# A change to a kernel

A Trainium2 kernel in Tile for eight cores. Each change is traced through the code before it is run; then its result is given, and at the end why.

## The inputs

From the reference program:

~~~python
D_MODEL = 1024
BATCH = 1
SEQ = 512
DEPTH = 2
LRU_WIDTH = D_MODEL
LRU_BLOCKS = 8
LRU_BLOCK = LRU_WIDTH // LRU_BLOCKS
CONV_WIDTH = 4
LRU_C = 8.0
FOX_HEADS = 16
FOX_HEAD_DIM = D_MODEL // FOX_HEADS
FOX_WIDTH = FOX_HEADS * FOX_HEAD_DIM
FOX_BLOCK = 128
MLSTM_HEADS = 8
MLSTM_HEAD_DIM = D_MODEL // MLSTM_HEADS
MLSTM_WIDTH = MLSTM_HEADS * MLSTM_HEAD_DIM
MLSTM_CHUNK = 64
N_BRANCHES = 3
PEER_HEADS = 8
PEER_TOPK = 16
N_KEYS = 128
N_EXPERTS = N_KEYS * N_KEYS
PEER_QDIM = 256
PEER_HALF = PEER_QDIM // 2
PEER_BLOCK = 64
NORM_EPS = 1e-6
IN_SIZES = (LRU_WIDTH, 3 * FOX_WIDTH, FOX_HEADS, 3 * MLSTM_WIDTH, 2 * MLSTM_HEADS, MLSTM_WIDTH, N_BRANCHES * D_MODEL)
IN_COLS = LRU_WIDTH + 3 * FOX_WIDTH + FOX_HEADS + 3 * MLSTM_WIDTH + 2 * MLSTM_HEADS + MLSTM_WIDTH + N_BRANCHES * D_MODEL
kernel_name = 'hybrid_rglru_fox_mlstm_peer'
~~~

The reference program's inputs, by name, type and shape, before any split over the cores:

~~~text
x: bfloat16 [1, 512, 1024]
norm1_w: bfloat16 [2, 1024]
w_in: bfloat16 [2, 1024, 11296]
lru_conv_w: bfloat16 [2, 4, 1024]
lru_conv_b: bfloat16 [2, 1024]
lru_wa: bfloat16 [2, 8, 128, 128]
lru_ba: bfloat16 [2, 1024]
lru_wx: bfloat16 [2, 8, 128, 128]
lru_bx: bfloat16 [2, 1024]
lru_lambda: bfloat16 [2, 1024]
fox_fgate_b: bfloat16 [2, 16]
mlstm_igate_b: bfloat16 [2, 8]
mlstm_fgate_b: bfloat16 [2, 8]
mlstm_norm_w: bfloat16 [2, 1024]
merge_gate_b: bfloat16 [2, 3072]
w_br_lru: bfloat16 [2, 1024, 1024]
w_br_fox: bfloat16 [2, 1024, 1024]
w_br_mlstm: bfloat16 [2, 1024, 1024]
w_out: bfloat16 [2, 1024, 1024]
norm2_w: bfloat16 [2, 1024]
peer_wq: bfloat16 [2, 1024, 2048]
peer_subkeys1: bfloat16 [2, 128, 128]
peer_subkeys2: bfloat16 [2, 128, 128]
peer_u: bfloat16 [2, 16384, 1024]
peer_v: bfloat16 [2, 16384, 1024]
final_norm_w: bfloat16 [1024]
~~~

## The kernel

This version passes the check below. Parts that the changes do not touch are left out, as marked.

~~~python
from contextlib import ExitStack
import concourse.bass as bass
from concourse import mybir
from concourse.kernels.custom_comms.mesh import tile_mesh_allgather_device, tile_mesh_alltoall_device
BF = mybir.dt.bfloat16
F16 = mybir.dt.float16
F32 = mybir.dt.float32
U32 = mybir.dt.uint32
ALU = mybir.AluOpType
AF = mybir.ActivationFunctionType
AX = mybir.AxisListType
G8 = [list(range(8))]
EPS = 1e-6
NEG = -3.0e38
C3 = ("core_a", "core_b", "hbm")
def input_shard_spec():
    return {
        "lru_conv_w": (None, None, C3),
        "lru_conv_b": (None, C3),
        "lru_wa": (None, C3, None, None),
        "lru_ba": (None, C3),
        "lru_wx": (None, C3, None, None),
# ... lines 23 to 31 left out
def kernel(tc, ins, outs):
    nc = tc.nc
    V, A, PE, GP, SP = nc.vector, nc.scalar, nc.tensor, nc.gpsimd, nc.sync
    pid = SP.partition_id()
    pidv = V.partition_id()
    NLE, EXPT, GELU = "natural_log_exp_and_others", "exp_and_others", "gelu_apprx_tanh_and_others"
    HF = [slice(0, 32), slice(32, 64)]
# ... lines 39 to 44 left out
    ):
        def mm_ps(name, dt=F32):
            return pp.tile([128, 512 if dt == F32 else 1024], dt, name=name, tag="mm")
        def sm_ps(name, dt=F32):
            return pp.tile([128, 512 if dt == F32 else 1024], dt, name=name, tag="sm")
        BUFS = {"E1": 3, "P": 2, "PT": 2, "Et": 2}
        def tl(name, shape, dt, tag):
            return ap_.tile(list(shape), dt, name=name, tag=tag, bufs=BUFS.get(tag, 1))
        def big(name, shape=(128, 8, 1024), dt=BF):
            return wp.tile(list(shape), dt, name=name, tag="big", bufs=5)
        def after(dma, inst):
            tc.add_manual_dep(dma.ins, inst.ins.name,
                              mybir.DependencyInfo(mybir.DependencyClass.Sync, mybir.DependencyReason.SCHED_ONLY),
                              reason="order")
        def preload(s):
            A.preload_act_table_set(s)
        preload(NLE)
        xin = big("xin", (128, 2, 4, 1024), BF)
        x_sb = xin[:, 0]
# ... lines 64 to 69 left out
        rows = cp.tile([128, 128], BF, name="rows")
# ... lines 71 to 73 left out
        SEG = dict(lru=0, fq=1024, fk=2048, fv=3072, mq=4112, mk=5136, mv=6160, mo=7200,
                   g0=8224, g1=9248, g2=10272)
        WO = {s: i * 128 for i, s in enumerate(("lru", "fq", "fk", "mq", "mk", "mo", "g0", "g1", "g2", "fv", "mv", "g"))}
        def load_win(l, split=False):
            wt = wp.tile([128, 8 * 1568], BF, name=f"win{l}", tag="win")
            wl = ins["w_in"][l].rearrange("(k p) c -> p k c", p=128)
            v = {s: wt[:, 8 * o:8 * o + 1024].rearrange("p (k c) -> p k c", k=8) for s, o in WO.items()}
            vv = wt[:, 8 * WO["fv"]:8 * WO["fv"] + 2048].rearrange("p (k c) -> p k c", k=8)
            v["v"] = vv
            v["fv"], v["mv"] = vv[:, :, 0:128], vv[:, :, 128:256]
            wax = wt[:, 8 * 1536:8 * 1536 + 256].rearrange("p (a c) -> p a c", a=2)
            wgl = cp.tile([128, 8, 32], BF, name=f"wgl{l}", tag="wgl")
            def ld(s):
                return SP.dma_start(out=v[s], in_=wl[:, :, bass.ds(SEG[s] + pid * 128, 128)])
            SP.dma_start(out=wgl[:, :, 0:16], in_=wl[:, :, 4096:4112])
            SP.dma_start(out=wgl[:, :, 16:32], in_=wl[:, :, 7184:7200])
            wg = v["g"]
            V.memset(wg, 0.0)
            for c, off in ((0, bass.ds(2 * pidv, 1)), (32, bass.ds(1 + 2 * pidv, 1)),
                           (64, bass.ds(24 + pidv, 1)), (96, bass.ds(16 + pidv, 1))):
                V.tensor_copy(wg[:, :, c:c + 1], wgl[:, :, off])
            ld("lru")
            ld("fq")
            SP.dma_start(out=wax[:, 0, :], in_=ins["lru_wa"][l, 0])
            SP.dma_start(out=wax[:, 1, :], in_=ins["lru_wx"][l, 0])
            v["wa"], v["wx"] = wax[:, 0, :], wax[:, 1, :]
            segs = ("fk", "fv", "mv", "mq", "mk", "mo", "g0", "g1", "g2") if l else ("fk", "mo", "fv", "mv", "g0", "mq", "mk", "g1", "g2")
            def rest(ss, m=None):
                for s in ss:
                    d = ld(s)
                    if m is not None:
                        after(d, m)
            if split:
                rest(segs[:3])
                return v, lambda m: rest(segs[3:], m)
            rest(segs)
            return v
        w_cur = load_win(0)
        for q, (r, src) in enumerate((
# ... lines 113 to 117 left out
                (54, ins["lru_lambda"][:, :]), (56, ins["mlstm_norm_w"][:, :]))):
            (A if q % 2 == 0 else GP).dma_start(out=rows[r:r + src.shape[0], :], in_=src)
        gbb = cp.tile([128, 2], BF, name="gbb")
        V.memset(gbb[:], 0.0)
# ... lines 122 to 124 left out
        identh = cp.tile([128, 128], F16, name="identh")
        identb = cp.tile([128, 128], BF, name="identb")
# ... lines 127 to 130 left out
        onesb = cp.tile([128, 128], BF, name="onesb")
        V.memset(onesb[:], 1.0)
        maskb = cp.tile([128, 128], F16, name="maskb")
# ... lines 134 to 136 left out
        mask01 = cp.tile([128, 128], F16, name="mask01")
# ... lines 138 to 140 left out
        iota = cp.tile([128, 128], F16, name="iota")
# ... lines 142 to 147 left out
        sel2 = cp.tile([128, 8, 8, 16], F16, name="sel2")
        GP.tensor_copy(sel2[0:64], sel[0:64, 0:8])
        GP.tensor_copy(sel2[64:128], sel[64:128, 8:16])
        self_ = cp.tile([128, 3, 128], F32, name="selrows")
# ... lines 152 to 156 left out
        selcol = cp.tile([128, 2], F32, name="selcol")
# ... lines 158 to 161 left out
        one11 = cp.tile([128, 1], F32, name="one11")
        V.memset(one11[:], 1.0)
        epsc = cp.tile([128, 1], F32, name="epsc")
        V.memset(epsc[:], EPS)
        tiny = cp.tile([128, 1], F32, name="tiny")
        V.memset(tiny[:], 1e-37)
        ones256 = onesb[:, 0:1].broadcast_to([128, 256])
        PTV = (0, 2, 3)
        def bass_pair(t, base):
            return [t[:, base:base + 128], t[:, base + 256:base + 384]]
        ssq = cp.tile([128, 12], F32, name="ssq")
        junk = tl("junk", [128, 2, 1024], BF, "D4")
        def stat(i):
            if i % 2 == 0:
                A.activation(junk[:, 0, :], x_sb[:, i, :], AF.Square, accum_out=ssq[:, i:i + 1])
            else:
                V.tensor_tensor_reduce(junk[:, 1, :], x_sb[:, i, :], x_sb[:, i, :], 1.0, 0.0, ALU.mult, ALU.add,
                                       ssq[:, i:i + 1])
        def scale(i):
            A.activation(ssq[:, 4 + i:5 + i], ssq[:, i:i + 1], AF.Ln, bias=epsc[:], scale=1.0 / 1024)
            A.activation(ssq[:, 8 + i:9 + i], ssq[:, 4 + i:5 + i], AF.Exp, scale=-0.5)
            V.tensor_scalar(xs[:, i, :], x_sb[:, i, :], ssq[:, 8 + i:9 + i], None, ALU.mult)
        stat(0)
        stat(1)
        scale(0)
        stat(2)
        stat(3)
        for i in range(1, 4):
            scale(i)
        cps = sm_ps("cps", BF)
        PE.transpose(cps[:, 0:128], rows[:], identb[:])
        cols = cp.tile([128, 128], F32, name="cols")
        V.tensor_copy(cols[:], cps[:, 0:128])
        n1 = lambda l: cols[:, 8 * l:8 * l + 8]
        n2 = lambda l: cols[:, 16 + 8 * l:24 + 8 * l]
        nf = cols[:, 32:40]
        cw = lambda l, k: cols[:, 40 + 4 * l + k:41 + 4 * l + k]
        cvec = lambda j, l: cols[:, 48 + 2 * j + l:49 + 2 * j + l]
        xnT = tl("xnT0", [128, 8, 512], F16, "xnT")
        tps = [(mm_ps if k % 2 == 0 else sm_ps)("tp", F16) for k in range(8)]
        for i in range(4):
            for k in range(8):
                PE.transpose(tps[k][:, i * 128:(i + 1) * 128], xs[:, i, k * 128:(k + 1) * 128], identh[:])
        for k in range(8):
            if k % 2 == 0:
                V.tensor_scalar(xnT[:, k, :], tps[k][:, 0:512], n1(0)[:, k:k + 1], None, ALU.mult)
            else:
                A.activation(xnT[:, k, :], tps[k][:, 0:512], AF.Copy, scale=n1(0)[:, k:k + 1])
        gb = cp.tile([128, 2], F32, name="gb")
        A.copy(gb[:], gbb[:])
        half = cp.tile([128, 16], F32, name="half")
        V.tensor_scalar(half[:, 0:4], cols[:, 50:54], 0.5, None, ALU.mult)
        V.tensor_scalar(half[:, 4:10], cols[:, 58:64], 0.5, None, ALU.mult)
        V.tensor_scalar(half[:, 10:12], cols[:, 56:58], 0.5, None, ALU.mult)
        hba = lambda l: half[:, l:l + 1]
        hbx = lambda l: half[:, 2 + l:3 + l]
        hgb = lambda l, b: half[:, 4 + 3 * l + b:5 + 3 * l + b]
        hnw = lambda l: half[:, 10 + l:11 + l]
        lamt = cp.tile([128, 12], F32, name="lamt")
        lam = cols[:, 54:56]
        A.activation(lamt[:, 0:2], lam, AF.Abs)
        A.activation(lamt[:, 2:4], lamt[:, 0:2], AF.Exp, scale=-1.0)
        A.activation(lamt[:, 4:6], lamt[:, 2:4], AF.Ln, bias=one11[:])
        V.tensor_scalar(lamt[:, 6:8], lam, -1.0, 0.0, ALU.mult, ALU.max)
        V.tensor_tensor(lamt[:, 8:10], lamt[:, 4:6], lamt[:, 6:8], ALU.add)
        kk = cp.tile([128, 4], F32, name="kk")
        V.tensor_scalar(kk[:, 0:2], lamt[:, 8:10], 4.0, None, ALU.mult)
        V.tensor_scalar(kk[:, 2:4], lamt[:, 8:10], -4.0, None, ALU.mult)
        tsel = cp.tile([128, 16], F32, name="tsel")
        V.tensor_reduce(tsel[:], sel[:, :, :, 0], axis=AX.X, op=ALU.add)
        tselh = cp.tile([128, 16], F16, name="tselh")
        V.tensor_copy(tselh[:], tsel[:])
        hmask = cp.tile([128, 8], F32, name="hmask")
        V.tensor_reduce(hmask[:], sel[:, :, :, 0].rearrange("p t h -> p h t"), axis=AX.X, op=ALU.add)
        xT = cp.tile([128, 8, 64], F32, name="xT")
        def own_x():
            xop = sm_ps("xop", BF)
            for k in range(8):
                PE.transpose(xop[:, k * 64:(k + 1) * 64], xo[:, k * 128:(k + 1) * 128], identb[0:64, 0:64])
            V.tensor_copy(xT[:].rearrange("p k t -> p (k t)"), xop[:, 0:512])
        class Rms:
            def __init__(self, wcol, out, sl=slice(0, 64)):
                self.wcol, self.out, self.sl, self.n = wcol, out, sl, sl.stop - sl.start
            def pre(self, ks=slice(0, 8)):
                n, sl = self.n, self.sl
                if ks.start == 0:
                    self.sq = tl("sq", [128, 8, 64], BF, "mhh")
                    self.xw = tl("xw", [128, 8, 64], F32, "mh")
                A.activation(self.sq[:, ks, 0:n], xT[:, ks, sl], AF.Square)
                V.tensor_tensor(self.xw[:, ks, 0:n], xT[:, ks, sl],
                                self.wcol[:, ks].unsqueeze(2).broadcast_to([128, ks.stop - ks.start, n]), ALU.mult)
            def mm(self):
                n = self.n
                ps = sm_ps("rms")
                for k in range(8):
                    PE.matmul(ps[:, 0:n], lhsT=onesb[:], rhs=self.sq[:, k, 0:n], start=(k == 0), stop=(k == 7))
                rs = tl("rs", [128, 2, 64], F32, "rs")
                A.activation(rs[:, 0, 0:n], ps[:, 0:n], AF.Ln, bias=epsc[:], scale=1.0 / 1024)
                A.activation(rs[:, 1, 0:n], rs[:, 0, 0:n], AF.Exp, scale=-0.5)
                V.tensor_tensor(self.out, self.xw[:, :, 0:n], rs[:, 1:2, 0:n].broadcast_to([128, 8, n]), ALU.mult)
        UT = wp.tile([128, 16, 8, 128], BF, name="UT")
        def load_u(l, i):
            return SP.dma_start(out=UT[:, i].rearrange("p k e -> p (k e)"),
                                in_=ins["peer_u"][l][i * 128:(i + 1) * 128, :])
        class Ustream:
            def __init__(self, end):
                self.i, self.end = 0, end
            def go(self, n):
                for _ in range(n):
                    i = self.i
                    if i >= self.end:
                        return
                    utp = mm_ps("utp", BF)
                    for k in range(8):
                        PE.transpose(utp[:, k * 128:(k + 1) * 128], UT[:, i, k, :], identb[:])
                    (V.tensor_copy if i % 2 == 0 else A.copy)(UT[:, i].rearrange("p k e -> p (k e)"), utp[:])
                    self.i += 1
        class Mixer:
            def __init__(self, l, w, xnT):
                self.l, self.w, self.xnT = l, w, xnT
                self.first = None
                self.scr = big(f"scr{l}", (128, 4096), F32)
                self.grow = self.scr[:, 0:2048].rearrange("p (j t) -> p j t", j=4)
                self.gz = self.grow[:, 1, :]
                self.lr = self.grow
                self.negc = self.scr[:, 2048:3072].rearrange("p (j t) -> p j t", j=2)
                self.Mb = self.scr[:, 3072:3584]
                self.og = self.scr[:, 3584:4096]
                self.zp = tl("zp", [128, 515], F32, "zp")
                V.memset(self.zp[:, 0:3], 0.0)
                self.lrx = tl("lrx", [128, 512], F32, "lrx")
                self.fqT = tl("fqT", [128, 512], F16, "fqT")
                self.fkT = tl("fkT", [128, 512], F16, "fkT")
                self.mqT = tl("mqT", [128, 512], F16, "mqT")
                self.mkT = tl("mkT", [128, 512], F16, "mkT")
                self.vx = tl("vx", [128, 4, 257], F16, "vx")
                V.memset(self.vx[:, :, 256:257], 1.0)
                self.xc = tl("xc", [128, 512], F32, "xc")
                self.xch = tl("xch", [128, 512], F16, "E1")
                self.yb = tl("yb", [128, 4, 128], F16, "E1")
                self.snd = tl("snd", [128, 8, 6, 64], F16, "A8")
                self.fst = tl("fst", [128, 4, 3, 2], F32, "fst")
                self.ss = tl("ss", [128, 2, 512], F32, "D4")
                self.col = tl("col", [128, 4, 5], F32, "col")
                self.Em = tl("Em", [128, 1280], F16, "C4")
                self.mst = tl("mst", [128, 4, 12], F32, "mst")
                self.mh = None
                self.mr = tl("mr", [128, 8], F32, "mr")
                self.mhh = None
                self.P, self.PT, self.sp, self.rp = {}, {}, {}, {}
            def proj(self, seg, h):
                ps = mm_ps("proj")
                for k in range(8):
                    m = PE.matmul(ps[:, 0:256], lhsT=self.w[seg][:, k, :], rhs=self.xnT[:, k, 256 * h:256 * h + 256],
                                  start=(k == 0), stop=(k == 7))
                    if h == 1 and self.first is None:
                        self.first = m
                return ps[:, 0:256]
            def hs(self, h):
                return slice(256 * h, 256 * h + 256)
            def p_lru(self, h):
                A.copy(self.zp[:, 3 + 256 * h:259 + 256 * h], self.proj("lru", h))
            def p_g(self, h):
                A.activation(self.gz[:, self.hs(h)], self.proj("g", h), AF.Identity, bias=gb[:, self.l:self.l + 1])
            def p_fq(self, h):
                A.activation(self.fqT[:, self.hs(h)], self.proj("fq", h), AF.Copy, scale=0.125)
            def p_fk(self, h):
                V.tensor_copy(self.fkT[:, self.hs(h)], self.proj("fk", h))
            def p_mq(self, h):
                A.activation(self.mqT[:, self.hs(h)], self.proj("mq", h), AF.Copy, scale=128.0 ** -0.5)
            def p_mk(self, h):
                V.tensor_copy(self.mkT[:, self.hs(h)], self.proj("mk", h))
            def p_v(self, i):
                vps = mm_ps("vps")
                for k in range(8):
                    PE.matmul(vps[:, 0:256], lhsT=self.xnT[:, k, i * 128:(i + 1) * 128], rhs=self.w["v"][:, k, :],
                              start=(k == 0), stop=(k == 7))
                V.tensor_copy(self.vx[:, i, 0:256], vps[:, 0:256])
            def slot(self, s, h):
                return self.snd[:, :, s, HF[h]]
            def tok(self, apx):
                return apx.rearrange("p (r j) -> p r j", r=8)
            def p_gate(self, b, h):
                A.activation(self.slot(3 + b, h), self.tok(self.proj(f"g{b}", h)), AF.Identity, bias=hgb(self.l, b), scale=0.5)
            def p_og(self, h):
                og = self.og[:, self.hs(h)]
                A.activation(og, self.proj("mo", h), AF.Tanh, scale=0.5)
                V.tensor_scalar(og, og, 1.0, hnw(self.l), ALU.add, ALU.mult)
            def g_chain(self, h):
                g, hs = self.grow, self.hs(h)
                gz = self.gz[:, hs]
                t = self.og[:, hs]
                A.activation(t, gz, AF.Abs)
                A.activation(t, t, AF.Exp, scale=-1.0)
                A.activation(t, t, AF.Ln, bias=one11[:])
                V.scalar_tensor_tensor(t, gz, 0.0, t, ALU.min, ALU.subtract)
                V.tensor_tensor_scan(g[:, 3, hs], ones256, t, 0.0 if h == 0 else g[:, 3, 255:256], ALU.mult, ALU.add)
            def g_fix(self, h):
                hs = self.hs(h)
                V.tensor_copy(self.grow[96:97, 3, hs], self.gz[96:97, hs])
            def conv(self, h):
                l, zp, hs = self.l, self.zp, self.hs(h)
                xc = self.xc[:, hs]
                o = 256 * h
                V.tensor_scalar(xc, zp[:, 3 + o:259 + o], cw(l, 3), cvec(0, l), ALU.mult, ALU.add)
                for k in range(3):
                    V.scalar_tensor_tensor(xc, zp[:, k + o:k + o + 256], cw(l, k), xc, ALU.mult, ALU.add)
            def lru_gates(self, h):
                hs = self.hs(h)
                A.copy(self.xch[:, hs], self.xc[:, hs])
                rp = self.rp[h] = mm_ps("rp")
                PE.matmul(rp[:, 0:256], lhsT=self.w["wa"], rhs=self.xch[:, hs], start=True, stop=True)
                PE.matmul(rp[:, 256:512], lhsT=self.w["wx"], rhs=self.xch[:, hs], start=True, stop=True)
            def lru_act(self, h):
                l, hs, lr, rp = self.l, self.hs(h), self.lr, self.rp[h]
                t3, l0, l1, l2 = self.lrx[:, hs], lr[:, 0, hs], lr[:, 1, hs], lr[:, 2, hs]
                A.activation(l0, rp[:, 0:256], AF.Tanh, bias=hba(l), scale=0.5)
                A.activation(l1, rp[:, 256:512], AF.Tanh, bias=hbx(l), scale=0.5)
                A.activation(l2, l0, AF.Exp, bias=kk[:, 2 + l:3 + l], scale=kk[:, 2 + l:3 + l])
                A.activation(l0, l0, AF.Tanh, bias=kk[:, l:l + 1], scale=kk[:, l:l + 1])
                V.tensor_tensor(t3, l2, l2, ALU.mult)
                V.scalar_tensor_tensor(t3, t3, 1.0, l0, ALU.add, ALU.mult)
                V.scalar_tensor_tensor(l1, l1, 1.0, self.xc[:, hs], ALU.add, ALU.mult)
            def lru_end(self, h):
                hs, lr, t3 = self.hs(h), self.lr, self.lrx[:, self.hs(h)]
                A.activation(t3, t3, AF.Ln, bias=tiny[:])
                A.activation(t3, t3, AF.Exp, scale=0.5)
                V.scalar_tensor_tensor(lr[:, 1, hs], lr[:, 1, hs], 0.5, t3, ALU.mult, ALU.mult)
                V.tensor_tensor_scan(lr[:, 0, hs], lr[:, 2, hs], lr[:, 1, hs], 0.0 if h == 0 else lr[:, 0, 255:256],
                                     ALU.mult, ALU.add)
            def lru_out(self, h):
                A.copy(self.slot(0, h), self.tok(self.lr[:, 0, self.hs(h)]))
            def m_eps(self, h):
                hs = self.hs(h)
                eps_ = sm_ps("eps_")
                PE.matmul(eps_[:, 0:256], lhsT=self_[:, 2, :], rhs=self.grow[:, 3, hs], start=True, stop=True)
                V.tensor_tensor_scan(self.Mb[:, hs], ones256, eps_[:, 0:256], 0.0 if h == 0 else self.Mb[:, 255:256],
                                     ALU.mult, ALU.max)
            def m_col(self, h):
                colp = sm_ps("colp")
                for jj in range(2):
                    j = 2 * h + jj
                    PE.matmul(colp[:, 4 * jj:4 * jj + 2], lhsT=self.grow[:, 3, j * 128:(j + 1) * 128], rhs=selcol[:],
                              start=True, stop=True)
                    PE.matmul(colp[:, 4 * jj + 2:4 * jj + 3], lhsT=self.Mb[0:1, j * 128:(j + 1) * 128], rhs=one11[0:1, :],
                              start=True, stop=True)
                c = self.col[:, 2 * h:2 * h + 2, :]
                V.tensor_copy(c[:, :, 0:3], colp[:, 0:8].rearrange("p (j x) -> p j x", j=2)[:, :, 0:3])
                V.tensor_tensor(c[:, :, 3], c[:, :, 1], c[:, :, 2], ALU.add)
                A.activation(c[:, :, 4], c[:, :, 3], AF.Exp, scale=-1.0)
            EB = {0: [(0, [(0, 0, 0), (1, 1, 256)], 384)],
                  1: [(384, [(0, 2, 0), (1, 2, 256)], 512), (896, [(2, 2, 0), (3, 3, 256)], 384)]}
            def epos(self, j, i):
                for base, blks, _ in self.EB[i // 2]:
                    for jj, q0, o in blks:
                        if jj == j:
                            return base + o + (i - q0) * 128
            def m_sp(self, h):
                for gi, (base, blks, n) in enumerate(self.EB[h]):
                    sp = self.sp[gi] = sm_ps("sp")
                    for j, q0, o in blks:
                        w = (2 * h + 2 - q0) * 128
                        PE.matmul(sp[:, o:o + w], lhsT=self.mkT[:, j * 128:(j + 1) * 128],
                                  rhs=self.mqT[:, q0 * 128:q0 * 128 + w], start=True, stop=True)
            def m_E(self, h):
                for gi, (base, blks, n) in enumerate(self.EB[h]):
# ... lines 428 to 432 left out
                    E = self.Em[:, base:base + n]
# ... lines 434 to 458 left out
            def m_ln(self, h):
                mst, mh, mr = self.mst, self.mh, self.mr
                A.activation(mr[:, 2 * h:2 * h + 2], mst[:, 2 * h:2 * h + 2, 9], AF.Ln, bias=epsc[:])
                A.activation(mr[:, 4 + 2 * h:6 + 2 * h], mr[:, 2 * h:2 * h + 2], AF.Exp, scale=-0.5)
                if self.mhh is None:
                    self.mhh = tl("mhh", [128, 4, 128], F16, "mhh")
                for i in (2 * h, 2 * h + 1):
                    V.tensor_scalar(self.mhh[:, i, :], mh[:, i, :], mst[:, i, 8:9], mr[:, 4 + i:5 + i],
                                    ALU.subtract, ALU.mult)
            def m_out(self, h):
                mtp = sm_ps("mtp", F16)
                for i in range(2):
                    PE.transpose(mtp[:, i * 128:(i + 1) * 128], self.mhh[:, 2 * h + i, :], identh[:])
                V.tensor_tensor(self.slot(2, h), self.tok(mtp[:, 0:256]), self.tok(self.og[:, self.hs(h)]), ALU.mult)
            def f_negc(self, h):
                hs = self.hs(h)
                ncp = sm_ps("ncp")
                for x in range(2):
                    PE.matmul(ncp[:, 256 * x:256 * x + 256], lhsT=self_[:, x, :], rhs=self.grow[:, 3, hs], start=True, stop=True)
                A.copy(self.negc[:, :, hs], ncp[:].rearrange("p (x t) -> p x t", x=2))
            def f_S(self, qt):
                n = (qt + 1) * 128
                fst = self.fst[:, qt]
                for x in range(2):
                    S = mm_ps("S")
                    hp = slice(64 * x, 64 * x + 64)
                    PE.matmul(S[:, 0:n], lhsT=self.fqT[hp, qt * 128:n], rhs=self.fkT[hp, 0:n], start=True, stop=False)
                    PE.matmul(S[:, n - 128:n], lhsT=identh[:], rhs=maskb[:], start=False, stop=True)
                    V.tensor_tensor_reduce(self.ss[:, x, 0:n], S[:, 0:n], self.negc[:, x, 0:n], 1.0, NEG, ALU.add, ALU.max,
                                           fst[:, 0, x:x + 1])
                V.tensor_scalar(fst[:, 1, :], fst[:, 0, :], -1.0, None, ALU.mult)
            def f_E(self, qt):
                n = (qt + 1) * 128
                fst = self.fst[:, qt]
                P = self.P[qt] = tl("P", [128, 2, 512], F16, "P")
                for x in range(2):
                    A.activation(P[:, x, 0:n], self.ss[:, x, 0:n], AF.Exp, bias=fst[:, 1, x:x + 1],
                                 accum_out=fst[:, 2, x:x + 1])
                V.reciprocal(fst[:, 0, :], fst[:, 2, :])
            def f_T(self, qt):
                n = (qt + 1) * 128
                ptp = sm_ps("ptp", F16)
                for x in range(2):
                    for j in range(qt + 1):
                        PE.transpose(ptp[:, x * n + j * 128:x * n + (j + 1) * 128], self.P[qt][:, x, j * 128:(j + 1) * 128],
                                     identh[:])
                PT = self.PT[qt] = tl("PT", [128, 1024], F16, "PT")
                (V.tensor_copy if qt in PTV else A.copy)(PT[:, 0:2 * n], ptp[:, 0:2 * n])
            def f_O(self, qt):
                n = (qt + 1) * 128
                op = sm_ps("op")
                for x in range(2):
                    for j in range(qt + 1):
                        PE.matmul(op[:, 64 * x:64 * x + 64], lhsT=self.PT[qt][:, x * n + j * 128:x * n + (j + 1) * 128],
                                  rhs=self.vx[:, j, 64 * x:64 * x + 64], start=(j == 0), stop=(j == qt))
                V.tensor_tensor(self.yb[:, qt, :].rearrange("p (x d) -> p x d", x=2),
                                op[:, 0:128].rearrange("p (x d) -> p x d", x=2),
                                self.fst[:, qt, 0, :].unsqueeze(2).broadcast_to([128, 2, 64]), ALU.mult)
            def f_Y(self, qt):
                ytp = sm_ps("ytp", F16)
                PE.transpose(ytp[:, 0:128], self.yb[:, qt, :], identh[:])
                r0 = 4 * (qt % 2)
                V.tensor_copy(self.snd[:, r0:r0 + 4, 1, HF[qt // 2]], ytp[:, 0:128].rearrange("p (r j) -> p r j", r=4))
            def whole(self, us):
                seq(self, us, """g0 lru0 g1 lru1 gch0 conv0 fq0 gch1 conv1 fk0 fix0 fix1 mq0 mk0 lrug0 eps0 negc0 lrug1
                    EXPT lact0 og0 v0 v1 S0 col0 lact1 og1 sp0 NLE E0 eps1 negc1 S1 mE0 fq1 T0 E1 lend0 fk1 nps0 O0 T1
                    mq1 lend1 Y0 mk1 col1 O1 ln0 v2 S2 sp1 Y1 v3 E2 mout0 lout0 S3 mE1 gate00 gate01 T2 E3 lout1
                    gate10 nps1 O2 gate11 T3 gate20 Y2 ln1 O3 gate21 u Y3 mout1""")
            def part1(self, us, hook1, hook2):
                seq(self, us, "g0 lru0 fq0")
                hook1()
                seq(self, us, "gch0 conv0 fk0 v0")
                hook2()
                seq(self, us, """fix0 v1 lrug0 eps0 negc0 mq0 EXPT lact0 og0 mk0 S0 col0 sp0 E0 gate00 S1 mE0 gate10 T0
                    E1 gate20 nps0""")
            def part2(self, us):
                seq(self, us, """g1 lru1 NLE gch1 O0 T1 fq1 conv1 fk1 fix1 lend0 Y0 O1 mq1 mk1 eps1 negc1 ln0 lrug1 Y1
                    v2 EXPT lact1 og1 NLE v3 mout0 lout0 S2 col1 sp1 u E2 S3 mE1 gate01 T2 E3 lend1 gate11 nps1 O2 T3
                    gate21 Y2 ln1 lout1 u O3 Y3 mout1""")
        def seq(m, us, text):
            names = dict(g=m.p_g, lru=m.p_lru, fq=m.p_fq, fk=m.p_fk, mq=m.p_mq, mk=m.p_mk, v=m.p_v, og=m.p_og,
                         gch=m.g_chain, fix=m.g_fix, conv=m.conv, lrug=m.lru_gates, lact=m.lru_act, lend=m.lru_end,
                         lout=m.lru_out, eps=m.m_eps, col=m.m_col, sp=m.m_sp, mE=m.m_E, nps=m.m_nps, ln=m.m_ln,
                         mout=m.m_out, negc=m.f_negc, S=m.f_S, E=m.f_E, T=m.f_T, O=m.f_O, Y=m.f_Y)
            for t in text.split():
                if t in ("EXPT", "NLE"):
                    preload(EXPT if t == "EXPT" else NLE)
                elif t == "u":
                    us.go(1)
                elif t.startswith("gate"):
                    m.p_gate(int(t[4]), int(t[5]))
                else:
                    names[t[:-1]](int(t[-1]))
        class Vphase:
            def __init__(self, l, act, wrc, vt):
                self.l, self.act, self.wrc, self.vt = l, act, wrc, vt
            def coef(self, hh):
                for i4 in range(4):
                    s4 = slice(4 * i4, 4 * i4 + 4)
                    wv_ = self.wrc[hh][:, :, s4, :].rearrange("p r i t -> p i r t")
                    V.tensor_tensor(wv_, self.act[:].rearrange("p i (r t) -> p i r t", r=8)[:, s4, :, HF[hh]],
                                    wv_, ALU.mult)
                self.ysn = tl("ysn", [128, 8, 8, 32], F16, "D4")
            def k(self, hh, k):
                vp = mm_ps("vp")
                for i in range(16):
                    m = PE.matmul(vp[:, 0:256], lhsT=self.vt[i // 8][:, i % 8, k * 128:(k + 1) * 128],
                              rhs=self.wrc[hh][:, :, i, :], start=(i == 0), stop=(i == 15))
                (V.tensor_copy if k % 2 == 0 else A.copy)(
                    self.ysn[:, :, k, :], vp[:, 0:256].rearrange("p (r t) -> p r t", r=8))
                return m
            def send(self):
                self.yrc = tl("yrc", [128, 8, 8, 32], F16, "C4")
                tile_mesh_alltoall_device(tc, self.yrc[:].rearrange("p r k t -> p r (k t)"),
                                          self.ysn[:].rearrange("p r k t -> p r (k t)"), replica_groups=G8)
            def red(self, hh):
                yp = sm_ps("yp")
                for r in range(8):
                    PE.matmul(yp[:, 0:256], lhsT=identh[:], rhs=self.yrc[:, r].rearrange("p k t -> p (k t)"),
                              start=(r == 0), stop=(r == 7))
                V.tensor_tensor(xT[:, :, HF[hh]], xT[:, :, HF[hh]],
                                yp[:, 0:256].rearrange("p (k t) -> p k t", k=8), ALU.add)
        def final_half(hh, rms, fT):
            ob = tl("ob", [32, 1024], BF, "Et")
            fp = sm_ps("fp", BF)
            for k in range(8):
                PE.transpose(fp[0:32, k * 128:(k + 1) * 128], fT[:, k, :], identb[:])
            V.tensor_copy(ob[:, 0:512], fp[0:32, 0:512])
            A.copy(ob[:, 512:1024], fp[0:32, 512:1024])
            og_ = big(f"og{hh}", (32, 8, 1024))
            tile_mesh_allgather_device(tc, og_[:], ob[:], "R p f -> S p R f", replica_groups=G8)
            SP.dma_start(out=outs[0][0, 256 * hh:256 * hh + 256, :].rearrange("(r t) d -> t r d", r=8), in_=og_[:])
        own_x()
        def load_merge(l, dep):
            wbr = []
            for nme in ("w_br_lru", "w_br_fox", "w_br_mlstm", "w_out"):
                t = big(f"{nme}_{l}")
                for q in range(4):
                    d = SP.dma_start(out=t[:, 2 * q:2 * q + 2, :],
                                     in_=ins[nme][l].rearrange("(k p) c -> p k c", p=128)[:, 2 * q:2 * q + 2, :])
                    if dep is not None:
                        after(d, dep)
                wbr.append(t)
            return wbr[:3], wbr[3]
        def load_sub(l):
            t = tl("subn", [128, 2, 128], BF, "subn")
            SP.dma_start(out=t[:, 0, :], in_=ins["peer_subkeys1"][l])
            SP.dma_start(out=t[:, 1, :], in_=ins["peer_subkeys2"][l])
            return t
        mix = Mixer(0, w_cur, xnT)
        us_next = Ustream(12)
        for l in range(2):
            w = w_cur
            us = us_next
            if l == 0:
                wbr, wo = load_merge(0, None)
                subn = load_sub(0)
                for i in range(12):
                    load_u(0, i)
                mix.whole(us)
            else:
                subn = load_sub(1)
                mix.part2(us)
                wbr, wo = load_merge(1, mix.first)
            rcvb = big(f"rcv{l}", (128, 4096), F32)
            rcv = rcvb[:, 0:1536].bitcast(F16).rearrange("p (r s t) -> p r s t", r=8, s=6)
            tile_mesh_alltoall_device(tc, rcv.rearrange("p r s t -> p r (s t)"),
                                      mix.snd[:].rearrange("p r s t -> p r (s t)"), replica_groups=G8)
            subT = tl("subT", [128, 2, 128], BF, "subT")
            sbp = sm_ps("sbp", BF)
            for j in range(2):
                PE.transpose(sbp[:, j * 128:(j + 1) * 128], subn[:, j, :], identb[:])
            V.tensor_copy(subT[:].rearrange("p j n -> p (j n)"), sbp[:, 0:256])
            wq = [wp.tile([128, 8, 1024], BF, name=f"wq0_{l}", tag="win"), big(f"wq1_{l}")]
            us.go(8)
            preload(EXPT)
            A.activation(rcv[:, :, 3:6, :], rcv[:, :, 3:6, :], AF.Tanh)
            preload(NLE)
            mT = tl("mT", [128, 8, 64], F16, "mT")
            macc = rcvb[:, 1536:3072].rearrange("p (b j t) -> p b j t", b=3, j=8)
            for b in range(3):
                mp = mm_ps("mp")
                for j in range(8):
                    for k in range(8):
                        m = PE.matmul(mp[:, j * 64:(j + 1) * 64], lhsT=wbr[b][:, k, j * 128:(j + 1) * 128],
                                      rhs=rcv[:, k, b, :], start=(k == 0), stop=(k == 7))
                        if b == 0 and j == 0 and k == 0:
                            for hf in range(2):
                                for q in range(4):
                                    after(SP.dma_start(out=wq[hf][:, 2 * q:2 * q + 2, :],
                                                       in_=ins["peer_wq"][l].rearrange("(k p) c -> p k c", p=128)[
                                                           :, 2 * q:2 * q + 2, hf * 1024:(hf + 1) * 1024]), m)
                        if k == 7 and j % 4 == 3 and b == 2:
                            js = slice(j - 3, j + 1)
                            V.scalar_tensor_tensor(macc[:, b, js], rcv[:, js, 3 + b, :], 1.0,
                                                   mp[:, (j - 3) * 64:(j + 1) * 64].rearrange("p (j t) -> p j t", j=4),
                                                   ALU.add, ALU.mult)
                            V.tensor_tensor(mT[:, js], macc[:, 0, js], macc[:, 2, js], ALU.add)
                if b < 2:
                    V.scalar_tensor_tensor(macc[:, b], rcv[:, :, 3 + b, :], 1.0, mp[:].rearrange("p (j t) -> p j t", j=8),
                                           ALU.add, ALU.mult)
                if b == 1:
                    V.tensor_tensor(macc[:, 0], macc[:, 0], macc[:, 1], ALU.add)
            us.go(2)
            hown = tl("hown", [128, 8, 64], F16, "hown")
            r2 = Rms(n2(l), hown[:])
            xps = [mm_ps("xp"), mm_ps("xp")]
            for jh in range(2):
                xp = xps[jh]
                ks = slice(4 * jh, 4 * jh + 4)
                for j in range(4):
                    for k in range(8):
                        PE.matmul(xp[:, j * 64:(j + 1) * 64], lhsT=wo[:, k, (4 * jh + j) * 128:(4 * jh + j + 1) * 128],
                                  rhs=mT[:, k, :], start=(k == 0), stop=(k == 7))
                xk = xT[:, ks].rearrange("p k t -> p (k t)")
                V.scalar_tensor_tensor(xk, xp[:, 0:256], 0.5, xk, ALU.mult, ALU.add)
                r2.pre(ks)
            us.go(1)
            r2.mm()
            us.go(16)
            hnT = tl(f"hnT{l}", [128, 8, 512], F16, "xnT")
            tile_mesh_allgather_device(tc, hnT[:].rearrange("p k (r t) -> p k r t", r=8), hown[:],
                                       "R p k t -> S p k R t", replica_groups=G8)
            qT = tl("qT", [128, 2, 4, 16, 8], F16, "zp")
            qps = [sm_ps("qp"), sm_ps("qp")]
            for hw in range(2):
                for hf in range(2):
                    for h in range(4 * hw, 4 * hw + 4):
                        c = (h % 4) * 256 + hf * 128
                        for k in range(8):
                            PE.matmul(qps[hf][:, h * 64:(h + 1) * 64], lhsT=wq[hw][:, k, c:c + 128],
                                      rhs=hown[:, k, :], start=(k == 0), stop=(k == 7))
            sps = [sm_ps("s1p"), sm_ps("s2p")]
            for hf in range(2):
                (V.tensor_copy if hf == 0 else A.copy)(
                    qT[:, hf], qps[hf][:].rearrange("p (h t T) -> p T t h", h=8, T=4))
            for hf in range(2):
# ... lines 696 to 702 left out
            wsnb = big(f"wsn{l}", (128, 2, 8, 16, 8, 4), F16)
            v1 = tl("v1", [128, 4, 16], F32, "v1")
            v2 = tl("v2", [128, 4, 16], F32, "v2")
            i1 = tl("i1", [128, 4, 16], U32, "i1")
            for T in range(4):
# ... lines 708 to 710 left out
                tr2 = tl("tr2", [128, 128], F32, "fqT")
                V.max(v1[:, T, 0:8], s1)
                V.match_replace(tr1[:], v1[:, T, 0:8], s1, NEG)
                V.max(v1[:, T, 8:16], tr1[:])
                V.max_index(i1[:, T, 0:8], v1[:, T, 0:8], s1)
                V.max_index(i1[:, T, 8:16], v1[:, T, 8:16], tr1[:])
                V.max(v2[:, T, 0:8], s2)
                V.match_replace(tr2[:], v2[:, T, 0:8], s2, NEG)
                V.max(v2[:, T, 8:16], tr2[:])
            cand = tl("cand", [128, 4, 100], F32, "vx")
            V.tensor_tensor(cand[:, :, 0:64].rearrange("p T (a b) -> p T a b", a=4),
                            v1[:, :, 0:4].unsqueeze(3).broadcast_to([128, 4, 4, 16]),
                            v2[:].unsqueeze(2).broadcast_to([128, 4, 4, 16]), ALU.add)
            V.tensor_tensor(cand[:, :, 64:100].rearrange("p T (a b) -> p T a b", a=12),
                            v1[:, :, 4:16].unsqueeze(3).broadcast_to([128, 4, 12, 3]),
                            v2[:, :, 0:3].unsqueeze(2).broadcast_to([128, 4, 12, 3]), ALU.add)
            ct = tl("ct", [128, 4, 16], F32, "ct")
            for T in range(4):
# ... lines 729 to 735 left out
            V.tensor_tensor(sm[:, 0], ct[:], b16(ct[:, :, 0:1]), ALU.subtract)
            V.tensor_tensor(sm[:, 2], v1[:], b16(v1[:, :, 0:1]), ALU.subtract)
            V.scalar_tensor_tensor(z[:, 2, :], v1[:, :, 0], -1.0, v1[:, :, 0], ALU.mult, ALU.max)
            V.scalar_tensor_tensor(z[:, 3, :], v2[:, :, 0], -1.0, v2[:, :, 0], ALU.mult, ALU.max)
            V.tensor_tensor(z[:, 2, :], z[:, 2, :], z[:, 3, :], ALU.add)
            V.tensor_tensor(z[:, 2, :], z[:, 2, :], sm[:, 0, :, 15], ALU.subtract)
            V.tensor_tensor(z[:, 4, :], ct[:, :, 15], v2[:, :, 0], ALU.subtract)
            V.scalar_tensor_tensor(z[:, 5, :], z[:, 2, :], -(2.0 ** -19), z[:, 4, :], ALU.mult, ALU.add)
            V.tensor_tensor(sm[:, 5], b16(z[:, 5, :].unsqueeze(2)), v1[:], ALU.subtract)
            V.tensor_scalar(sm[:, 5], sm[:, 5], 1.0, None, ALU.min)
            sc = tl("sc", [128, 4, 128], F32, "Et")
            V.tensor_tensor(sc[:], sps[1][:].rearrange("p (T n) -> p T n", T=4),
                            v2[:, :, 0:1].broadcast_to([128, 4, 128]), ALU.subtract)
            def load_v(j, m):
                for q in range(4):
                    after(SP.dma_start(out=vt[j][:, 2 * q:2 * q + 2, :],
                                       in_=vsrc[:, 8 * j + 2 * q:8 * j + 2 * q + 2, :]), m)
            up_ = [None]
            def u_tile(i, part=0):
                if us.i <= i + 1:
                    us.end = 16
                    us.go(i + 2 - us.i)
                up = up_[0] = mm_ps("up") if part < 2 else up_[0]
                for k in ((0, 1, 2, 3, 4, 5, 6, 7), (0, 1, 2, 3), (4, 5, 6, 7))[part]:
                    m = PE.matmul(up[:], lhsT=UT[:, i, k, :], rhs=hnT[:, k, :], start=(k == 0), stop=(k == 7))
                if part == 1:
                    return
                if i == 0:
                    if l == 0:
                        for ii in range(12, 16):
                            after(load_u(0, ii), m)
                    load_v(0, m)
                A.activation(act[:, i, :], up[:], AF.Gelu_apprx_tanh)
            preload(GELU)
            ui = 0
            while ui < 6:
                u_tile(ui)
                ui += 1
            preload(NLE)
            ehl = tl("ehl", [128, 2, 512], F16, "xc")
            elo = tl("elo", [128, 512], F16, "mkT")
# ... lines 777 to 780 left out
            A.activation(sm[:, 3], sm[:, 2], AF.Exp)
            for hh, hp in enumerate((slice(0, 64), slice(64, 128))):
                A.activation(ehl[hp, hh, :], scf[hp, :], AF.Copy, scale=4096.0)
                V.scalar_tensor_tensor(elo[hp, :], scf[hp, :], 4096.0, ehl[hp, hh, :], ALU.mult, ALU.subtract)
                SP.dma_start(out=ehl[slice(64, 128) if hh == 0 else slice(0, 64), hh, :], in_=elo[hp, :])
            preload(GELU)
            V.tensor_reduce(z[:, 0, :], sm[:, 1], axis=AX.X, op=ALU.add)
# ... lines 788 to 810 left out
            def er_mm(t):
                er = sm_ps("er")
                er_last[0] = PE.matmul(er[:], lhsT=sel2[:, t % 8].rearrange("p h k -> p (h k)"), rhs=ehl[:, t // 8, :],
                          start=True, stop=True)
                ec = tl("ec", [128, 512], F16, "E1")
                A.activation(ec[:], er[:], AF.Copy, scale=1.0 / 4096)
                return er, ec
            def p_mm(t, er, ec):
                if t % 2 == 0:
                    pair[0] = tl("Pm", [128, 2, 4, 128], F16, "P"), tl("Am", [128, 2, 4, 128], F16, "PT")
                Pm, Am = pair[0][0][:, t % 2], pair[0][1][:, t % 2]
                for T in range(4):
                    V.scalar_tensor_tensor(Pm[:, T, :], er[:, T * 128:(T + 1) * 128], rw[:, 0, T, t:t + 1],
                                           ec[:, T * 128:(T + 1) * 128], ALU.is_ge, ALU.mult)
                    (V if T < 2 else GP).tensor_scalar(Am[:, T, :], iota[:], rw[:, 2, T, t:t + 1], rw[:, 1, T, t:t + 1],
                                                       ALU.is_equal, ALU.mult)
                return Pm, Am
            wrc = [wrb[:, 0], wrb[:, 1]]
            wsn = [wsnb[:, 0], wsnb[:, 1]]
            def w_mm(t, pa):
                hh, tt = t // 8, t % 8
                wps = mm_ps("wps")
                for T in range(4):
                    PE.matmul(wps[:, T * 128:(T + 1) * 128], lhsT=pa[0][:, T, :], rhs=pa[1][:, T, :], start=True, stop=True)
                A.copy(wsn[hh][:, :, :, tt, :].rearrange("p c i T -> p (c i) T"),
                       wps[:].rearrange("p (T ci) -> p ci T", T=4))
                if tt == 7:
                    tile_mesh_alltoall_device(tc, wrc[hh].rearrange("p r i t -> p r (i t)"),
                                              wsn[hh].rearrange("p c i t T -> p c (i t T)"), replica_groups=G8)
            vph = Vphase(l, act, wrc, vt)
            vk = 0
            while ui < 10:
                u_tile(ui)
                ui += 1
            ers = [er_mm(0), er_mm(1)]
            pa = p_mm(0, *ers[0])
            load_v(1, er_last[0])
            if l == 0:
                w_cur, win_rest = load_win(1, True)
            for t in range(16):
                if t < 14:
                    ers.append(er_mm(t + 2))
                nxt = p_mm(t + 1, *ers[t + 1]) if t < 15 else None
                if l == 0 and t == 9:
                    win_rest(er_last[0])
                if t < 12:
                    u_tile(10 + t // 2, 1 + t % 2)
                if t == 11:
                    vph.coef(0)
                if t >= 12:
                    vph.k(0, vk)
                    vk += 1
                w_mm(t, pa)
                pa = nxt
            if l == 0:
                for i in range(8):
                    after(load_u(1, i), er_last[0])
            while vk < 8:
                m = vph.k(0, vk)
                vk += 1
                if l == 0 and vk == 5:
                    for i in range(8, 16):
                        after(load_u(1, i), m)
            vph.send()
            yA = vph.yrc
            vph.coef(1)
            for k in range(3):
                vph.k(1, k)
            vph2 = Vphase(l, act, wrc, vt)
            vph2.yrc = yA
            preload(NLE)
            vph2.red(0)
            if l == 0:
                xown = tl("xown", [128, 8, 64], F16, "hown")
                rr = [Rms(n1(1), xown[:, :, HF[h]], HF[h]) for h in range(2)]
            else:
                fTs = [tl(f"fT{h}", [128, 8, 32], BF, f"fT{h}") for h in range(2)]
                rr = [Rms(nf, fTs[h][:], HF[h]) for h in range(2)]
            rr[0].pre()
            vph.k(1, 3)
            rr[0].mm()
            if l == 0:
                xnT = tl("xnT1", [128, 8, 512], F16, "xnT")
                def ag(h):
                    tile_mesh_allgather_device(
                        tc, xnT[:, :, 256 * h:256 * h + 256].rearrange("p k (r t) -> p k r t", r=8), xown[:, :, HF[h]],
                        "R p k t -> S p k R t", replica_groups=G8)
                ag(0)
            else:
                vph.k(1, 4)
                final_half(0, rr[0], fTs[0])
            for k in range(4 if l == 0 else 5, 8):
                vph.k(1, k)
            vph.send()
            if l == 0:
                us_next = Ustream(16)
                mix = Mixer(1, w_cur, xnT)
                def redb():
                    vph.red(1)
                    rr[1].pre()
                def rmsb():
                    rr[1].mm()
                    ag(1)
                mix.part1(us_next, redb, rmsb)
            else:
                vph.red(1)
                rr[1].pre()
                rr[1].mm()
                final_half(1, rr[1], fTs[1])
~~~

## The check

Each version is built for the chip and then run in the instruction-level simulator with its race detector on. The run must end, and the outputs must be finite and agree with the reference within bounds. A version can fail by a data race, a semaphore race, a deadlock, NaN or inf, wrong values, a read of memory that it has not written, or a refusal by the build. The simulator fills memory that was never written with NaN and refuses most reads of bytes that still belong to an earlier tile. Tile gives a tile its slot at its first write; tiles of one tag take their slots in the order in which the code first writes them, while other ready work may be reordered; a deadlock over slots is found when the kernel is built. The race detector takes semaphore waits and drains, with what follows from them, as order. Queue order serves between TensorE's matmuls and transposes, except in the row-tile case below; on another engine it does not order a compute instruction's write after an earlier compute instruction's read, whatever the distance. It also counts as data races, when nothing orders them, two engines on one PSUM bank and 32-partition quadrant, reads included; two matmuls from different row tiles of one tiling mode into one bank and quadrant; and two Pool instructions in which different Q7 cores both read or both write the same 16 partitions, the cores being counted from each operand's start partition. A wait on an engine's compute instruction covers its earlier compute instructions. Most reads of SBUF or PSUM bytes last written under another tensor's name are refused, padding included.

## Change 1, to the kernel above

~~~diff
--- before.py
+++ after.py
@@ -191,7 +191,7 @@
         cps = sm_ps("cps", BF)
         PE.transpose(cps[:, 0:128], rows[:], identb[:])
         cols = cp.tile([128, 128], F32, name="cols")
-        V.tensor_copy(cols[:], cps[:, 0:128])
+        A.copy(cols[:], cps[:, 0:128])
         n1 = lambda l: cols[:, 8 * l:8 * l + 8]
         n2 = lambda l: cols[:, 16 + 8 * l:24 + 8 * l]
         nf = cols[:, 32:40]
@@ -203,7 +203,7 @@
             for k in range(8):
                 PE.transpose(tps[k][:, i * 128:(i + 1) * 128], xs[:, i, k * 128:(k + 1) * 128], identh[:])
         for k in range(8):
-            if k % 2 == 0:
+            if k % 2 == 0 or k == 7:
                 V.tensor_scalar(xnT[:, k, :], tps[k][:, 0:512], n1(0)[:, k:k + 1], None, ALU.mult)
             else:
                 A.activation(xnT[:, k, :], tps[k][:, 0:512], AF.Copy, scale=n1(0)[:, k:k + 1])
@@ -520,21 +520,23 @@
                 r0 = 4 * (qt % 2)
                 V.tensor_copy(self.snd[:, r0:r0 + 4, 1, HF[qt // 2]], ytp[:, 0:128].rearrange("p (r j) -> p r j", r=4))
             def whole(self, us):
-                seq(self, us, """g0 lru0 g1 lru1 gch0 conv0 fq0 gch1 conv1 fk0 fix0 fix1 mq0 mk0 lrug0 eps0 negc0 lrug1
-                    EXPT lact0 og0 v0 v1 S0 col0 lact1 og1 sp0 NLE E0 eps1 negc1 S1 mE0 fq1 T0 E1 lend0 fk1 nps0 O0 T1
-                    mq1 lend1 Y0 mk1 col1 O1 ln0 v2 S2 sp1 Y1 v3 E2 mout0 lout0 S3 mE1 gate00 gate01 T2 E3 lout1
-                    gate10 nps1 O2 gate11 T3 gate20 Y2 ln1 O3 gate21 u Y3 mout1""")
+                seq(self, us, "g0 lru0 g1 lru1")
+                own_x()
+                seq(self, us, """gch0 conv0 fq0 gch1 conv1 fk0 fix0 fix1 mq0 mk0 lrug0 v0 eps0 negc0 v1 lrug1
+                    EXPT lact0 og0 S0 col0 lact1 og1 sp0 NLE E0 eps1 negc1 S1 mE0 fq1 T0 E1 lend0 fk1 mq1 nps0 O0 T1
+                    lend1 mk1 Y0 col1 O1 ln0 v2 S2 sp1 Y1 v3 E2 mout0 lout0 S3 mE1 gate00 gate01 T2 E3 lout1
+                    gate10 gate11 T3 nps1 O2 gate20 O3 Y2 ln1 gate21 u Y3 mout1""")
             def part1(self, us, hook1, hook2):
                 seq(self, us, "g0 lru0 fq0")
                 hook1()
                 seq(self, us, "gch0 conv0 fk0 v0")
                 hook2()
-                seq(self, us, """fix0 v1 lrug0 eps0 negc0 mq0 EXPT lact0 og0 mk0 S0 col0 sp0 E0 gate00 S1 mE0 gate10 T0
+                seq(self, us, """fix0 v1 lrug0 mq0 eps0 negc0 EXPT lact0 og0 mk0 S0 col0 sp0 E0 gate00 S1 mE0 gate10 T0
                     E1 gate20 nps0""")
             def part2(self, us):
-                seq(self, us, """g1 lru1 NLE gch1 O0 T1 fq1 conv1 fk1 fix1 lend0 Y0 O1 mq1 mk1 eps1 negc1 ln0 lrug1 Y1
-                    v2 EXPT lact1 og1 NLE v3 mout0 lout0 S2 col1 sp1 u E2 S3 mE1 gate01 T2 E3 lend1 gate11 nps1 O2 T3
-                    gate21 Y2 ln1 lout1 u O3 Y3 mout1""")
+                seq(self, us, """g1 lru1 NLE gch1 O0 T1 fq1 conv1 fk1 fix1 lend0 Y0 mq1 O1 mk1 eps1 negc1 ln0 v2 lrug1 Y1
+                    EXPT lact1 og1 NLE v3 mout0 lout0 S2 col1 sp1 u E2 S3 mE1 gate01 T2 E3 gate11 T3 lend1 nps1 O2
+                    gate21 O3 Y2 ln1 lout1 u Y3 mout1""")
         def seq(m, us, text):
             names = dict(g=m.p_g, lru=m.p_lru, fq=m.p_fq, fk=m.p_fk, mq=m.p_mq, mk=m.p_mk, v=m.p_v, og=m.p_og,
                          gch=m.g_chain, fix=m.g_fix, conv=m.conv, lrug=m.lru_gates, lact=m.lru_act, lend=m.lru_end,
@@ -588,7 +590,6 @@
             og_ = big(f"og{hh}", (32, 8, 1024))
             tile_mesh_allgather_device(tc, og_[:], ob[:], "R p f -> S p R f", replica_groups=G8)
             SP.dma_start(out=outs[0][0, 256 * hh:256 * hh + 256, :].rearrange("(r t) d -> t r d", r=8), in_=og_[:])
-        own_x()
         def load_merge(l, dep):
             wbr = []
             for nme in ("w_br_lru", "w_br_fox", "w_br_mlstm", "w_out"):
@@ -630,16 +631,18 @@
                 PE.transpose(sbp[:, j * 128:(j + 1) * 128], subn[:, j, :], identb[:])
             V.tensor_copy(subT[:].rearrange("p j n -> p (j n)"), sbp[:, 0:256])
             wq = [wp.tile([128, 8, 1024], BF, name=f"wq0_{l}", tag="win"), big(f"wq1_{l}")]
-            us.go(8)
+            us.go(8 if l == 0 else 8)
             preload(EXPT)
             A.activation(rcv[:, :, 3:6, :], rcv[:, :, 3:6, :], AF.Tanh)
             preload(NLE)
             mT = tl("mT", [128, 8, 64], F16, "mT")
             macc = rcvb[:, 1536:3072].rearrange("p (b j t) -> p b j t", b=3, j=8)
             for b in range(3):
-                mp = mm_ps("mp")
+                mps = [mm_ps("mp")]
+                mps.append(mm_ps("mp") if b == 2 else mps[0])
                 for j in range(8):
                     for k in range(8):
+                        mp = mps[j // 4]
                         m = PE.matmul(mp[:, j * 64:(j + 1) * 64], lhsT=wbr[b][:, k, j * 128:(j + 1) * 128],
                                       rhs=rcv[:, k, b, :], start=(k == 0), stop=(k == 7))
                         if b == 0 and j == 0 and k == 0:
@@ -659,7 +662,7 @@
                                            ALU.add, ALU.mult)
                 if b == 1:
                     V.tensor_tensor(macc[:, 0], macc[:, 0], macc[:, 1], ALU.add)
-            us.go(2)
+            us.go(1 if l == 0 else 2)
             hown = tl("hown", [128, 8, 64], F16, "hown")
             r2 = Rms(n2(l), hown[:])
             xps = [mm_ps("xp"), mm_ps("xp")]
@@ -848,6 +851,8 @@
             if l == 0:
                 w_cur, win_rest = load_win(1, True)
             for t in range(16):
+                if t == 10:
+                    vph.coef(0)
                 if t < 14:
                     ers.append(er_mm(t + 2))
                 nxt = p_mm(t + 1, *ers[t + 1]) if t < 15 else None
@@ -855,8 +860,6 @@
                     win_rest(er_last[0])
                 if t < 12:
                     u_tile(10 + t // 2, 1 + t % 2)
-                if t == 11:
-                    vph.coef(0)
                 if t >= 12:
                     vph.k(0, vk)
                     vk += 1
~~~

### Trace

1. The hunks in order.
   - `A.copy(cols[:], cps[:, 0:128])` replaces the VectorE copy from an "sm" PSUM tile.
   - In the `xnT` loop, `k == 7` moves from ScalarE to VectorE.
   - `whole` calls `own_x()` after `g0 lru0 g1 lru1` and reorders tokens. `part1` and `part2` reorder tokens.
   - The outer `own_x()` goes.
   - `us.go(8 if l == 0 else 8)` is unchanged in effect.
   - `mp` becomes `mps`, with a second "mm" tile for `b == 2`.
   - `us.go(2)` becomes 1 at layer 0.
   - `vph.coef(0)` moves from t = 11, after `u_tile`, to the top of t = 10.

2. Is the `cols` copy legal? ScalarE reads PSUM and writes SBUF, and a bf16 source into an F32 destination is a conversion the copy allows. The writer is `PE.transpose(cps[:, 0:128], rows[:], identb[:])`; the copy still writes the whole of `cols` before `n1(0)` is read. Tile adds the wait. This closes on `A.copy(cols[:], cps[:, 0:128])` covering all 128 columns.

3. `k == 7` on VectorE: the operands become `tps[7][:, 0:512]` in PSUM, one PSUM tensor input, plus the per-partition scalar `n1(0)[:, 7:8]`. The twin line for even k has the same form. The output `xnT[:, 7, :]` is written in full, so nothing is left unwritten.

4. Does moving `own_x()` leave `xT` unwritten at a reader? At layer 0 the branch runs `mix.whole(us)`, which now calls `own_x()`. The first reader is `V.scalar_tensor_tensor(xk, xp[:, 0:256], 0.5, xk, ...)` in the merge, long after. Layer 1 uses `part1` and `part2`, which need no second call. `own_x` is a name of the enclosing function, defined before `whole` is called. Its `xop` is one "sm" tile, written by TensorE and read by the one VectorE copy, so it releases at once.

5. Token order in `whole`: does any consumer precede its producer?
   - `lrug0` follows `conv0`; `v0` and `v1` precede `nps0` and `O0`.
   - `mq1` and `mk1` precede `sp1`.
   - `T3` now precedes `nps1` and `O2`. "PT" has two buffers: `PT[2]` and `PT[3]` take the slots of `PT[0]` and `PT[1]`, whose readers `O0` and `O1` are earlier. `E3` precedes `T3`.
   - `O2` and `O3` precede `Y2` and `Y3`; `ln1` follows `nps1` and precedes `mout1`.
   The order holds on the printed lines; the body of `m_nps` is left out.

6. In `part1`, `mq0` moves ahead of `eps0`, and its `sp0` comes later. In `part2`, `v2` precedes `lrug1`; `rp` is one "mm" tile held from `lrug1` to `lact1`, and moving `v2` out of that gap shortens the queue behind it. `T3` precedes `O2` as before with two "PT" slots, `O0` and `O1` having come earlier. `lend1` still follows `lact1` and precedes `lout1`. No slot cycle appears. The eight `tp` tiles, live together, show at least four slots in each of "mm" and "sm".

7. `mps` for b = 2: at j = 3, k = 7, `mp = mps[0]` and the read is columns 0:256, written by j = 0..3 into the same tile. At j = 7, `mps[1]` is read at columns 256:512, written by j = 4..7 into that tile. For b = 0 and 1 both entries are one tile, and `mp[:]` after the loop covers all 512 columns. The Trainium skill's PSUM page counts two engines on one bank and quadrant as a collision; separate tiles only separate the VectorE read from the following matmuls.

8. `us.go(1)` at layer 0: `Ustream(12)` has done one in `whole`, up to eight more, then 1, 1, and `us.go(16)` stops at `if i >= self.end`. The total is still 12, i = 0..11, matching the loads `load_u(0, i)`. `u_tile` sets `us.end = 16` for the remainder. The count agrees.

9. `coef(0)` at t = 10: is everything it reads written by then? Its operands are `self.act[:].rearrange(...)[:, s4, :, HF[hh]]` and `self.wrc[hh][:, :, s4, :]`. `s4` runs 0:4, 4:8, 8:12, 12:16, so the last trip reads `act` rows 12, 13, 14 and 15, in the 32 tokens of each r.

10. `wrc[0]` is filled by the all-to-all in `w_mm` at `tt == 7`, that is t = 7. At the top of t = 10 this has already been issued, so Tile orders the read after it.

11. The writes to `act` are `A.activation(act[:, i, :], up[:], AF.Gelu_apprx_tanh)` in `u_tile`, after `if part == 1: return`. In the t loop, `u_tile(10 + t // 2, 1 + t % 2)` gives:
   - t = 0: row 10, part 1, returns with no write; t = 1: row 10, part 2, writes.
   - t = 8: row 14, part 1; t = 9: row 14, part 2, writes row 14.
   - t = 10: row 15, part 1, no write; t = 11: row 15, part 2, writes row 15.
   The new line `if t == 10: vph.coef(0)` stands ahead even of row 15's first four matmuls.

12. Can Tile put the read after the later write? Tile derives its dependencies from traced accesses; a read traced before a write becomes a write-after-read, so row 15's GELU must wait for `coef(0)`, the opposite order. In the old order `coef(0)` came after `u_tile` at t = 11, and the read followed the write. The change removes exactly that.

13. What do those bytes hold at layer 0? The allocation of `act` is left out, but every printed write to row 15 is the t = 11 GELU, so under the name `act` nothing has written it. The tile has its slot since row 0's write. The bytes are either never written, hence NaN, or last written under an earlier tile's name, hence refused. Either is a read of data the tile does not own. No deadlock arises, since the write waits on the read and not the reverse.

14. If NaN came in quietly it would go through `wrc[0]` into `vp` by `V.tensor_tensor(wv_, ..., ALU.mult)` and on to `xT`. The read comes first.

15. Weighing: steps 2 to 8 close. Step 11 is certain on every schedule and met in the first layer, since `coef(0)` reads `act[:, 15]` one trip before its only write. The forecast is a failure on reading memory that the tile has not written, with NaN downstream as the less likely way it would be reported.

Verdict before the run: it reads memory that it has not written, or goes out of bounds (chance of passing: 3 in 100).

### Result

The version read memory that it had not written, or went out of bounds.

~~~text
concourse.bass_interp.WorkerFailure: Worker process crashed during simulation: 1 (exit code 1), 2 (exit code 1), 3 (exit code 1), 4 (exit code 1), 5 (exit code 1), 6 (exit code 1), 7 (exit code 1), 8 (exit code 1)
Worker 1 raised RuntimeError: Attempt to read data for sbuf tensor act0_1476 (id: 85) accessed memory that's potentially conflicting with
- w_br_mlstm_0_332 (line 54, id: 58)
(The other workers' errors are in this exception's `raised`, and on stderr.)
~~~

## Trying a fix

Step 11 found this fault: `coef(0)` at the top of t = 10 reads `act` row 15 before its only GELU at t = 11. Step 13's refused case is the one reported: `act0_1476` still holds bytes last written as `w_br_mlstm_0_332`, a "big" tile of `load_merge`.

~~~diff
--- before.py
+++ after.py
@@ -852,6 +852,4 @@
                 w_cur, win_rest = load_win(1, True)
             for t in range(16):
-                if t == 10:
-                    vph.coef(0)
                 if t < 14:
                     ers.append(er_mm(t + 2))
@@ -861,4 +859,6 @@
                 if t < 12:
                     u_tile(10 + t // 2, 1 + t % 2)
+                if t == 11:
+                    vph.coef(0)
                 if t >= 12:
                     vph.k(0, vk)
~~~

With `coef(0)` after `u_tile(15, 2)` at t = 11, all sixteen rows of `act` are written before the read, in both layers. The rest of the change stays. The remaining risk is a second fault that the crash hid: a race or wrong value in the left-out `m_nps`. Steps 2 to 8 hold on the printed lines, so a pass is likely. Chance of passing: 88 in 100.

The patched version passed the check.

The run confirms that `coef(0)` after `u_tile(15, 2)` satisfies the check; the patched version was not run on a chip. This is a cure: all rows are written before the read. It adds no order that the passing kernel lacked. It gives up one part of the change, the earlier `coef(0)`, which cannot stand whole at t = 10. The other hunks stay and pass together; none was tested alone.

## Why change 1 failed

The rule is the check's refusal to read bytes last written under another tensor's name. Tile orders accesses as the code traces them, so a read traced before the only write of its row gets no wait for that write. Before the change, `coef(0)` stood after `u_tile` at t = 11, and that place protected it.

A chip would be harmed: the same order would multiply `wrc[0]` by old weights in expert group 15 (not run).

The trace in hindsight. Step 11 decided it, by running `u_tile(10 + t // 2, 1 + t % 2)` trip by trip. Step 12 rightly added that Tile orders the later write after the read, so no schedule rescues it.

Step 6 is false in "`T3` precedes `O2` as before": the old `part2` text reads `nps1 O2 T3`, so the change moved `T3` ahead. Its slot argument still holds, since `O0` and `O1` come earlier. The try's sentence that steps 2 to 8 hold on the printed lines was therefore too wide by this comparison.

Step 13 left two cases open because the allocation of `act` is left out; the message settles it as an earlier tile's bytes. Step 5 rested partly on the left-out `m_nps`. The patched version keeps the other edits and passes, which settles them for the simulator.

To carry over. When a consumer that reads a whole tile is moved earlier in a loop that fills the tile row by row, list the trip that finishes each row and compare the last one with the consumer's new place. A half-step that returns early, as `u_tile` does with part 1, has not written its row.
